# A change to a kernel

A Trainium2 kernel in raw Bass. Each change is traced through the code before it is run; then its result is given, and at the end why.

## The inputs

From the reference program:

~~~python
D_MODEL = 1024
BATCH = 1
SEQ = 256
DEPTH = 2
N_MIXERS = 3
EPS = 1e-6
RET_HEADS = 4
RET_QK_DIM = D_MODEL // RET_HEADS
RET_V_DIM = 2 * RET_QK_DIM
RET_CHUNK = 128
RET_ROPE_BASE = 10000.0
RET_IN = 2 * RET_HEADS * RET_QK_DIM + 2 * RET_HEADS * RET_V_DIM
GM_CHUNK = 128
GM_FFN = 6 * D_MODEL
GM_HALF = GM_FFN // 2
GM_GROUPS = 4
GM_GROUP_DIM = GM_HALF // GM_GROUPS
GRID_W = 64
NA_HEADS = 32
NA_HEAD_DIM = D_MODEL // NA_HEADS
NA_WIN_ROWS = 8
NA_WIN_COLS = 16
N_GROUPS = 4
EXPERTS_PER_GROUP = 4
N_EXPERTS = N_GROUPS * EXPERTS_PER_GROUP
TOP_K = 2
D_EXPERT = 512
kernel_name = 'hybrid_retention_gmlp_natten_grouped_moe_encoder'
_drawn_inputs = setup_inputs
def setup_inputs(seed: int = 0) -> dict:
    key = jax.random.key(seed)
    ks = jax.random.split(key, 24)
    f32 = jnp.float32
    n_ret = len(range(0, DEPTH, N_MIXERS))
    n_gm = len(range(1, DEPTH, N_MIXERS))
    n_na = len(range(2, DEPTH, N_MIXERS))
    def nrm(k, shape, scale):
        return jax.random.normal(k, shape, f32) * scale
    base_logit = np.log(2.0 ** (5.0 + np.arange(RET_HEADS)) - 1.0).astype(np.float32)
    return {
        'x': nrm(ks[0], (BATCH, SEQ, D_MODEL), 1.0),
        'c': nrm(ks[1], (BATCH, D_MODEL), 1.0),
        'norm_g': 1.0 + nrm(ks[2], (DEPTH, 2, D_MODEL), 0.02),
        'final_g': 1.0 + nrm(ks[3], (D_MODEL,), 0.02),
        'w_ada': nrm(ks[4], (DEPTH, D_MODEL, 6 * D_MODEL), 0.5 * D_MODEL ** -0.5),
        'b_ada': nrm(ks[5], (DEPTH, 6 * D_MODEL), 0.02),
        'ret_w_in': nrm(ks[6], (n_ret, D_MODEL, RET_IN), D_MODEL ** -0.5),
        'ret_decay_logit': jnp.asarray(base_logit)[None, None, :] + nrm(ks[7], (n_ret, 2, RET_HEADS), 0.1),
        'ret_w_out': nrm(ks[8], (n_ret, RET_HEADS * RET_V_DIM, D_MODEL), (RET_HEADS * RET_V_DIM) ** -0.5),
        'gm_w_in': nrm(ks[9], (n_gm, D_MODEL, GM_FFN), D_MODEL ** -0.5),
        'gm_ln_g': 1.0 + nrm(ks[10], (n_gm, GM_HALF), 0.02),
        'gm_ln_b': nrm(ks[11], (n_gm, GM_HALF), 0.02),
        'gm_w_s': nrm(ks[12], (n_gm, GM_GROUPS, GM_CHUNK, GM_CHUNK), GM_CHUNK ** -0.5),
        'gm_b_s': 1.0 + nrm(ks[13], (n_gm, GM_GROUPS, GM_CHUNK), 0.1),
        'gm_w_out': nrm(ks[14], (n_gm, GM_HALF, D_MODEL), GM_HALF ** -0.5),
        'na_w_qkv': nrm(ks[15], (n_na, D_MODEL, 3 * D_MODEL), D_MODEL ** -0.5),
        'na_rpb': nrm(ks[16], (n_na, NA_HEADS, 2 * NA_WIN_ROWS - 1, 2 * NA_WIN_COLS - 1), 0.05),
        'na_w_out': nrm(ks[17], (n_na, D_MODEL, D_MODEL), D_MODEL ** -0.5),
        'router_w': nrm(ks[18], (D_MODEL, N_EXPERTS), D_MODEL ** -0.5),
        'router_b': nrm(ks[19], (N_EXPERTS,), 0.01),
        'moe_w_gate_up': nrm(ks[20], (DEPTH, N_EXPERTS, D_MODEL, 2 * D_EXPERT), D_MODEL ** -0.5),
        'moe_w_down': nrm(ks[21], (DEPTH, N_EXPERTS, D_EXPERT, D_MODEL), D_EXPERT ** -0.5),
    }
def setup_inputs(seed=0):
    import zlib
    import numpy as np
    out = dict(_drawn_inputs(seed))
    spreads = {}
    factors = {}
    for name, (base, spread) in spreads.items():
        noise = np.random.default_rng([zlib.crc32(name.encode()), seed]).standard_normal(out[name].shape)
        drawn = base * np.exp(spread * noise) if base else spread * noise
        out[name] = __import__('jax').numpy.asarray(drawn.astype(out[name].dtype))
    for name, factor in factors.items():
        out[name] = (out[name] * factor).astype(out[name].dtype)
    return out
~~~

## The kernel

This version passes the check below. Parts that the changes do not touch are left out, as marked.

~~~python
from contextlib import ExitStack
import concourse.bass as bass
from concourse import mybir
F32 = mybir.dt.float32
F32R = mybir.dt.float32r
I32 = mybir.dt.int32
ALU = mybir.AluOpType
ACT = mybir.ActivationFunctionType
AX_X = mybir.AxisListType.X
P = 128
D = 1024
SEQ = 256
TT = SEQ // P
KC = D // P
EPS = 1e-6
HEADS = 4
V_DIM = 512
QK_SCALE = (D // HEADS) ** -0.5
GM_HALF = 3072
GM_GROUPS = 4
GROUPS = 4
PER_GROUP = 4
N_EXPERTS = GROUPS * PER_GROUP
D_EXPERT = 512
COLS = 1024
GRAN = 2 * COLS
RING = 6
SPLIT = 3
LEAD = SPLIT - 1
# ... lines 30 to 36 left out
for _name, _n in (("c", KC), ("b_ada", 2 * 6 * KC), ("norm_g", 2 * 2 * KC), ("router_w", KC * N_EXPERTS),
                  ("router_b", N_EXPERTS), ("decay", 2 * HEADS), ("ln_g", GM_HALF // P), ("ln_b", GM_HALF // P)):
    SMALL[_name] = (_at, _n)
# ... lines 40 to 77 stand in the diff
                 gate_bias: bass.AP, final_g: bass.AP, mix_w: bass.AP, mix_b: bass.AP, out: bass.AP):
    with ExitStack() as ctx:
        def sb(name, shape, dt=F32):
# ... lines 81 to 83 left out
        ring = sb("ring", [P, RING, 2, COLS])
        w_high = sb("w_high", [P, SPLIT, 2, COLS], F32R)
        w_low = sb("w_low", [P, SPLIT, 2, COLS], F32R)
        ada_acc = sb("ada_acc", [P, 2, COLS])
# ... lines 88 to 99 left out
        area = sb("area", [P, 8192])
        ones = sb("ones", [P, P])
        mod = sb("mod", [P, 2, 4, KC])
        c_act = sb("c_act", [P, KC])
# ... lines 104 to 114 left out
        over_f = sb("over_f", [P, 16])
        over_i = sb("over_i", [1, 2], I32)
        done_mark = sb("done_mark", [P, 4])
# ... lines 118 to 123 stand in the diff
        b_ada = small_of("b_ada").rearrange("p (l w k) -> p l w k", l=2, w=6)
        norm_g = small_of("norm_g").rearrange("p (l w k) -> p l w k", l=2, w=2)
        router_w = small_of("router_w").rearrange("p (k e) -> p k e", k=KC)
        router_b = small_of("router_b")
        decay_logit = small_of("decay")
        ln_g, ln_b = small_of("ln_g"), small_of("ln_b")
        qk = area[:, 0:4096].rearrange("p (w h c n) -> p w h c n", w=2, h=HEADS, c=2)
        ret_g = area[:, 0:4096].rearrange("p (t n) -> p t n", t=TT)
        v = area[:, 4096:8192].rearrange("p (t n) -> p t n", t=TT)
        dist = area[:, 4096:5120].rearrange("p (w n) -> p w n", w=2)
        rot = area[:, 5120:7168].rearrange("p (b w n) -> p b w n", b=2, w=2)
# ... lines 135 to 139 left out
        mix_bs = area[:, 6656:7168].rearrange("p (g n) -> p g n", g=GM_GROUPS)
        mix_rows = area[:, 7168:7680].rearrange("p (g n) -> p g n", g=GM_GROUPS)
        mix_add = area[:, 7680:8192].rearrange("p (b n) -> p b n", b=2)
# ... lines 143 to 148 left out
        x_in_s, small_s, const_s, decay_s = sem("x_landed"), sem("small_landed"), sem("const_landed"), sem("decay_landed")
        row_s = [sem(f"row_landed{i}") for i in range(5)]
        mix_s = sem("mix_landed")
# ... lines 152 to 155 left out
        mod_summed, mod_stored = sem("mod_summed"), sem("mod_stored")
# ... lines 157 to 159 left out
        group_act, group_dve = sem("group_act"), sem("group_dve")
        dve_chain, act_chain, pool_chain = sem("dve_chain"), sem("act_chain"), sem("pool_chain")
        rot_ready, rot_done = sem("rot_ready"), sem("rot_done")
# ... lines 163 to 167 left out
        mixed_done, mix_rows_done, mix_rows_s, mix_add_s = sem("mixed_done"), sem("mix_rows_done"), sem("mix_rows_s"), sem("mix_add_s")
        mix_scaled = sem("mix_scaled")
        z_ready = sem("z_ready")
# ... lines 171 to 184 left out
        def split_high(act, m, loops=0):
            n = N_OF[m]
            wait_landed(act, n, loops)
            if m >= SPLIT:
                act.wait_ge(w_used, loops * MOE_GRAN + m - SPLIT + 1)
            act.copy(w_high[:, m % SPLIT], ring[:, n % RING]).then_inc(high_ready, 1)
        def split_low(dve, m, loops=0):
            n = N_OF[m]
            dve.wait_ge(high_ready, loops * MOE_GRAN + m + 1)
            dve.tensor_tensor(w_low[:, m % SPLIT], ring[:, n % RING], w_high[:, m % SPLIT].bitcast(F32),
                              ALU.subtract).then_inc(low_ready, 1)
        @block.sync
        def _(sp):
# ... lines 198 to 223 left out
            sp.dma_start(const[:, :], const_in).then_inc(const_s, 16)
            sp.dma_start(area[:, 4096:5120], decay_in).then_inc(decay_s, 16)
# ... lines 226 to 233 left out
            sp.dma_start(rows[:, GATE_ROW[1, G2], :], gate_bias[3:4, :].to_broadcast([P, D])).then_inc(row_s[3], 16)
# ... lines 235 to 239 left out
            sp.dma_start(area[:, 6144:6656], mix_w).then_inc(mix_s, 16)
            sp.dma_start(area[:, 6656:7168], mix_b).then_inc(mix_s, 16)
# ... lines 242 to 253 left out
        def _(pe):
            def sum_mod(job, bank):
                pe.wait_ge(ada_dve, 4 * job + 4)
                pe.wait_ge(ada_pool, 3 * job + 3)
# ... lines 258 to 269 stand in the diff
                pe.wait_ge(xn_ready, 2 * stage + 2)
                for k in range(KC):
                    for t in range(TT):
                        last = pe.transpose(ps[:, k // 2, (k % 2) * SEQ + t * P:(k % 2) * SEQ + (t + 1) * P],
                                            xn[:, t, k * P:(k + 1) * P], ident)
                    if k % 2:
                        last.then_inc(xn_turned, 1)
            def dense_rows(m, act_high, act_low, bank, first, last_one, loops=0):
# ... lines 278 to 293 left out
            def dense_cols(m, bank, first):
                k0 = 2 * (m % 4)
                pe.wait_ge(low_ready, m + 1)
                for kc in range(2):
                    for cc in range(8):
                        for i, (w, a) in enumerate(((w_high, h_high), (w_high, h_low), (w_low, h_high))):
                            ins = pe.matmul(ps[:, bank + cc // 2, (cc % 2) * SEQ:(cc % 2 + 1) * SEQ],
                                            w[:, m % SPLIT, kc, cc * P:(cc + 1) * P], a[:, k0 + kc, :],
                                            start=(first and kc == 0 and i == 0 and cc % 2 == 0), stop=False,
# ... lines 303 to 306 left out
                return (lambda kc, t: h_high[:, k0 + kc, t * P:(t + 1) * P]), (lambda kc, t: h_low[:, k0 + kc, t * P:(t + 1) * P])
            def rows_of_piece(b):
# ... lines 309 to 324 stand in the diff
                if i in (3, 4):
                    pe.wait_ge(prob_ready, 2 * (i - 2))
                begin()
# ... lines 328 to 337 stand in the diff
                            for h in (2 * (i - 2), 2 * (i - 2) + 1):
                                for jt in range(TT):
                                    for c in range(2):
                                        last = pe.matmul(ps[:, 4 - bank + 2 + h % 2, jt * SEQ:(jt + 1) * SEQ],
                                                         qk[:, 1, h, c, jt * P:(jt + 1) * P], qk[:, 0, h, c, :],
                                                         start=(c == 0), stop=(c == 1))
                                last.then_inc(scores_done, 1)
                    if i < 2:
                        last = dense_cols(m, bank, j == 0)
                    else:
                        last = dense_rows(m, *rows_of_h(m), bank, True, j == 3)
                    last.then_inc(w_used, 1)
            for h in range(HEADS):
                pe.wait_ge(prob_ready, h + 1)
# ... lines 352 to 358 stand in the diff
                for t in range(TT):
                    for jt in range(TT):
                        last = pe.matmul(ps[:, 2 * h + t, :], prob[:, h, jt * SEQ + t * P:jt * SEQ + (t + 1) * P],
                                         v[:, jt, h * V_DIM:(h + 1) * V_DIM], start=(jt == 0), stop=(jt == 1))
                last.then_inc(o_done, 1)
            def turn_gated(kp):
                for c in range(2):
                    for t in range(TT):
                        last = pe.transpose(ps[:, 4 + kp % 2, c * SEQ + t * P:c * SEQ + (t + 1) * P],
                                            ret_g[:, t, (2 * kp + c) * P:(2 * kp + c + 1) * P], ident)
                last.then_inc(turned, 1)
            pe.wait_ge(o_gated, 2 * HEADS)
            turn_gated(0)
            turn_gated(1)
# ... lines 373 to 382 stand in the diff
                    turn_gated(kp + 2)
            def gather(layer, g, g_next):
# ... lines 385 to 389 left out
                for t in range(TT):
                    last = pe.matmul(ps[:, 2, 0:PER_GROUP], sel[:, t, :], own_gates[:, t, :], start=(t == 0), stop=(t == 1))
                last.then_inc(gather_done, 1)
# ... lines 393 to 398 stand in the diff
                for t in range(TT):
                    for k in range(KC):
                        last = pe.matmul(ps[:, 4, t * N_EXPERTS:(t + 1) * N_EXPERTS], h_all[:, k, t * P:(t + 1) * P],
                                         router_w[:, k, :], start=(k == 0), stop=(k == KC - 1))
                last.then_inc(logits_done, 1)
# ... lines 404 to 407 left out
                pe.matmul(ps[:, 5, GROUPS:2 * GROUPS], ones[:, :], members[:, 0:GROUPS], start=False, stop=True)\
                    .then_inc(place_done, 1)
                pe.wait_ge(route_ready, layer + 1)
                for t in range(TT):
# ... lines 412 to 417 stand in the diff
                    began = {}
                    def up(e, j, s):
                        m = m0 + s
                        pe.wait_ge(low_ready, g * MOE_GRAN + (m + 1))
                        for kc in range(2):
                            k = 2 * j + kc
                            for i, (a, w) in enumerate(((h_high, w_high), (h_high, w_low), (h_low, w_high))):
                                for h in range(2):
                                    last = pe.matmul(ps[:, 2 * (e % 2) + h, :], a[:, k, 0:P],
                                                     w[:, m % SPLIT, kc, h * 512:(h + 1) * 512],
                                                     start=(k == 0 and i == 0), stop=(k == KC - 1 and i == 2))
                        last.then_inc(w_used, 1)
                    def turn_hid(e):
                        pe.wait_ge(hid_ready, g * PER_GROUP + (N_EXPERTS * layer + e + 1))
                        for f in range(4):
                            last = pe.transpose(ps[:, 6, f * P:(f + 1) * P], hid[:, e % 2, f * P:(f + 1) * P], ident)
                        last.then_inc(hid_turned, 1)
                    def down(e, j, s):
# ... lines 436 to 439 left out
                        for kc in range(2):
                            f = 2 * j + kc
                            for i, (a, w) in enumerate(((piece_high, w_high), (piece_high, w_low), (piece_low, w_high))):
                                for h in range(2):
                                    last = pe.matmul(ps[:, 4 + h, :], a[:, e % 2, f * P:(f + 1) * P],
                                                     w[:, m % SPLIT, kc, h * 512:(h + 1) * 512],
                                                     start=(e == 0 and f == 0 and i == 0), stop=(e == 3 and f == 3 and i == 2))
                        last.then_inc(w_used, 1)
                    for s, (e, kind, j) in enumerate(MOE_ORDER):
# ... lines 449 to 456 left out
                        if s == 4:
                            turn_hid(0)
                            for t in range(TT):
                                last = pe.transpose(ps[:, 7, t * P:(t + 1) * P], sel[:, t, :], ident)
# ... lines 461 to 476 left out
                with pe.If(flag > 0):
                    n_w = 0
                    for e in range(PER_GROUP):
                        for j in range(4):
                            n_w += 1
                            pe.wait_ge(o["w"], 16 * n_w)
                            for kc in range(2):
                                k = 2 * j + kc
                                for h in range(2):
                                    last = pe.matmul(ps[:, h, :], gathered[:, k, :], over_w[:, kc, h * 512:(h + 1) * 512],
                                                     start=(k == 0), stop=(k == KC - 1))
                            last.then_inc(o["used"], 1)
                        pe.wait_ge(o["hid"], e + 1)
                        for f in range(4):
                            last = pe.transpose(ps[:, 6, f * P:(f + 1) * P], hid[:, 0, f * P:(f + 1) * P], ident)
                        last.then_inc(o["turned"], 1)
                        pe.wait_ge(o["t_act"], e + 1)
                        for j in range(2):
                            n_w += 1
                            pe.wait_ge(o["w"], 16 * n_w)
                            for kc in range(2):
                                f = 2 * j + kc
                                for h in range(2):
                                    last = pe.matmul(ps[:, 4 + h, :], hid[:, 1, f * P:(f + 1) * P], over_w[:, kc, h * 512:(h + 1) * 512],
                                                     start=(e == 0 and f == 0), stop=(e == 3 and f == 3))
                            last.then_inc(o["used"], 1)
                    for t in range(TT):
                        last = pe.transpose(ps[:, 7, t * P:(t + 1) * P], sel[:, t, :], ident)
                    last.then_inc(o["sel_turned"], 1)
                    pe.wait_ge(o["y"], 2)
                    pe.wait_ge(o["sel_t"], 1)
                    for i, bank in enumerate((6, 7, 2, 3)):
                        pe.matmul(ps[:, bank, :], sel_t[:, (i // 2) * P:(i // 2 + 1) * P], y_slots[:, (i % 2) * 512:(i % 2 + 1) * 512],
                                  start=True, stop=True).then_inc(o["scattered"], 1)
            experts(0)
            turn_xn(2)
            pe.wait_ge(h_low_s, 2)
            for i in range(3):
# ... lines 515 to 529 stand in the diff
            last.then_inc(mix_rows_done, 1)
            pe.wait_ge(mix_rows_s, 1)
            for i in range(3):
                for j in range(4):
# ... lines 534 to 539 stand in the diff
                    pe.wait_ge(group_act, 4 * i + b + 10)
                    for c in (2 * b, 2 * b + 1):
                        ch = 8 * i + c
                        for t in range(TT):
                            last = pe.matmul(ps[:, 4 + b, (c % 2) * SEQ + t * P:(c % 2) * SEQ + (t + 1) * P],
                                             gv[:, t, ch * P:(ch + 1) * P], mix_ws[:, ch * P // (GM_HALF // GM_GROUPS), :],
                                             start=True, stop=True)
                    last.then_inc(mixed_done, 1)
                if i == 0:
                    pe.wait_ge(group_act, 9)
# ... lines 550 to 555 stand in the diff
        @block.scalar
        def _(act):
            chain = [0]
            def square_and_root(stage):
                for t in range(TT):
                    act.activation(xn[:, t, :], x[:, t, :], ACT.Square, accum_out=ssq[:, t:t + 1]).then_inc(squares_done, 1)
                act.wait_ge(squares_done, 2 * stage + 2)
# ... lines 563 to 569 stand in the diff
                                         scale=mod[:, layer, which + 1, k:k + 1], bias=mod[:, layer, which, k:k + 1])
                ins.then_inc(h_act, 1)
                if to_split:
                    act.wait_ge(h_act, stage + 1)
                    act.copy(h_high[:, 0:4, :], tmp[:, 0:4, :]).then_inc(h_high_s, 1)
                    act.wait_ge(h_dve, stage + 1)
                    act.copy(h_high[:, 4:8, :], tmp[:, 4:8, :]).then_inc(h_high_s, 1)
            def scale_ada(job, kp):
# ... lines 578 to 586 stand in the diff
                if m in ADA_WITH:
                    scale_ada(*ADA_WITH[m])
            act.wait_ge(small_s, 16)
            act.activation(c_act[:, :], small_of("c"), ACT.Silu).then_inc(c_ready, 1)
# ... lines 591 to 597 left out
            act.activation(lg[:, 1, :], lg[:, 0, :], ACT.Exp, scale=-1.0).then_inc(act_chain, 1)
# ... lines 599 to 605 left out
            for i in range(6):
# ... lines 607 to 612 left out
                if i < 2:
                    act.sem_inc(group_act, 1)
                    continue
                act.wait_ge(w_used, 4 * i + 4)
                bank = 4 * (i % 2)
                if i >= 4:
                    act.wait_ge(prob_ready, HEADS)
# ... lines 620 to 626 left out
                ins.then_inc(group_act, 1)
# ... lines 628 to 634 left out
            act.wait_ge(o_squares, 2 * HEADS)
            act.activation(std[:, :], ssq[:, :], ACT.Sqrt, scale=1.0 / V_DIM, bias=eps[:, :]).then_inc(o_std, 1)
            def piece_up(n, bank):
                act.wait_ge(turned, n + 1)
                act.copy(piece_high[:, n % 2, :], ps[:, bank, :]).then_inc(piece_high_s, 1)
# ... lines 640 to 656 stand in the diff
                        ins = act.activation(gathered[:, k, :], ps[:, 0, k * P:(k + 1) * P], ACT.Identity,
                                             scale=mod[:, layer, 3, k:k + 1], bias=mod[:, layer, 2, k:k + 1])
# ... lines 659 to 663 left out
                with act.Fori(0, GROUPS) as g:
                    for s in range(MOE_GRAN):
                        split_high(act, m0 + s + LEAD, g)
                        if s in (3, 7, 13, 19):
                            e = {3: 0, 7: 1, 13: 2, 19: 3}[s]
                            act.wait_ge(w_used, g * MOE_GRAN + (m0 + s + 1))
# ... lines 670 to 674 left out
                        if s == 4:
                            act.wait_ge(sel_turned, g + (GROUPS * layer + 1))
                            act.copy(sel_t[:, :], ps[:, 7, 0:SEQ]).then_inc(sel_t_s, 1)
                        if s == 21:
                            gathered_up(g + 1)
                    act.wait_ge(w_used, (g + 1) * MOE_GRAN + m0)
# ... lines 681 to 685 left out
                with act.If(flag > 0):
                    n_w = 0
                    def load(e, kind, j):
# ... lines 689 to 693 left out
                        act.dma_start(area[:, 6144:8192], stream[group * MOE_GRAN + at]).then_inc(o["w"], 16)
# ... lines 695 to 710 left out
            for i in range(3):
# ... lines 712 to 720 left out
                ins.then_inc(group_act, 1)
# ... lines 722 to 725 left out
            for i in range(3):
# ... lines 727 to 729 left out
                if i >= 1:
                    act.wait_ge(z_ready, 8 * i)
                for b in range(4):
                    act.activation(u_t[:, 2 * b:2 * b + 2, :], ps[:, 4 + b, :].rearrange("p (k n) -> p k n", k=2),
                                   ACT.Gelu).then_inc(group_act, 1)
                for kp in range(4):
                    act.wait_ge(z_ready, 8 * i + 2 * kp + 2)
# ... lines 737 to 740 left out
                    step(M_GM + 12 + 8 * i + 4 + kp + LEAD)
            experts(1)
            act.wait_ge(x_ready, 4)
            square_and_root(4)
# ... lines 745 to 756 stand in the diff
            pool.wait_ge(decay_s, 16)
            pool.wait_ge(lg_ready, 3)
            pool.wait_ge(xn_turned, 4)
            back = scratch[:, 0, :]
            for h in range(HEADS):
                pool.tensor_scalar(prob[:, h, :], dist[:, 0, :], lg[:, 5, h:h + 1], None, ALU.mult).then_inc(pool_chain, 1)
                pool.tensor_scalar(back, dist[:, 1, :], lg[:, 5, HEADS + h:HEADS + h + 1], None, ALU.mult).then_inc(pool_chain, 1)
# ... lines 764 to 792 stand in the diff
            def link(ins):
                links[0] += 1
                ins.then_inc(dve_chain, 1)
                dve.wait_ge(dve_chain, links[0])
            def add_ada(job, kp):
# ... lines 798 to 806 stand in the diff
                    dve.wait_ge(ada_dve, 4 * job + kp)
                    dve.scalar_tensor_tensor(acc, ring[:, n % RING, 0, :], c, acc, ALU.mult, ALU.add).then_inc(ada_dve, 1)
            def step(m):
                split_low(dve, m)
                if m in ADA_WITH:
                    add_ada(*ADA_WITH[m])
            def store_mod(job, bank):
                layer, which = JOBS[job]
                dve.wait_ge(mod_summed, job + 1)
                if (layer, which) in GATE_ROW:
                    r = GATE_ROW[layer, which]
                    dve.wait_ge(row_s[2 * layer + (which == G2)], 16)
                    for h in range(2):
                        ins = dve.tensor_tensor(rows[:, r, h * 512:(h + 1) * 512], ps[:, bank + h, :],
                                                rows[:, r, h * 512:(h + 1) * 512], ALU.add)
                    ins.then_inc(mod_stored, 1)
                    return
                to = mod[:, layer, {SH1: 0, SC1: 1, SH2: 2, SC2: 3}[which], :]
                if which in (SH1, SH2):
                    dve.tensor_tensor(to, ps[:, bank, 0:KC], b_ada[:, layer, which, :], ALU.add).then_inc(mod_stored, 1)
                else:
                    link(dve.scalar_tensor_tensor(to, ps[:, bank, 0:KC], 1.0, b_ada[:, layer, which, :], ALU.add, ALU.add))
                    dve.tensor_tensor(to, to, norm_g[:, layer, which // 3, :], ALU.mult).then_inc(mod_stored, 1)
            def scale_x(stage):
                dve.wait_ge(std_ready, stage + 1)
                link(dve.reciprocal(rstd[:, 0:TT], std[:, 0:TT]))
                for t in range(TT):
# ... lines 834 to 840 stand in the diff
                                            mod[:, layer, which + 1, k:k + 1], mod[:, layer, which, k:k + 1], ALU.mult, ALU.add)
                ins.then_inc(h_dve, 1)
                if to_split:
                    for half in range(2):
                        dve.wait_ge(h_high_s, stage + half + 1)
                        ks = slice(4 * half, 4 * half + 4)
                        ins = dve.tensor_tensor(h_low[:, ks, :], tmp[:, ks, :], h_high[:, ks, :].bitcast(F32), ALU.subtract)
                    ins.then_inc(h_low_s, 1)
            def add_output(n, row):
                dve.wait_ge(w_used, (M_RET_OUT + 8, M_GM + 36)[n])
# ... lines 851 to 866 left out
            dve.tensor_scalar(lg[:, 2, :], lg[:, 1, :], 1.0, None, ALU.add).then_inc(lg_ready, 1)
# ... lines 868 to 880 left out
            dve.tensor_tensor(lg[:, 5, :], lg[:, 4, :], lg[:, 3, :], ALU.subtract).then_inc(lg_ready, 1)
# ... lines 882 to 884 left out
            step(1)
            def probs(i):
                for h in (2 * (i - 2), 2 * (i - 2) + 1):
                    dve.wait_ge(scores_done, h + 1)
                    dve.wait_ge(decay_ready, h + 1)
                    dve.scalar_tensor_tensor(prob[:, h, :], ps[:, 4 - 4 * (i % 2) + 2 + h % 2, :], QK_SCALE, prob[:, h, :],
                                             ALU.mult, ALU.mult).then_inc(prob_ready, 1)
            for i in range(6):
# ... lines 893 to 899 stand in the diff
                dve.wait_ge(w_used, 4 * i + 4)
                if i == 0:
                    dve.wait_ge(h_low_s, 1)
                if i < 2:
                    for h in range(HEADS):
                        n = HEADS * i + h
                        if n >= 2:
                            dve.wait_ge(rot_done, n - 1)
# ... lines 908 to 911 left out
                        ins.then_inc(rot_ready, 1)
                    dve.wait_ge(rot_ready, HEADS * i + HEADS)
                    dve.sem_inc(group_dve, 1)
                elif i < 4:
                    if i == 2:
                        dve.wait_ge(rot_done, 2 * HEADS)
# ... lines 918 to 924 left out
            dve.wait_ge(group_act, 6)
            link(dve.reciprocal(rstd[:, :], std[:, :]))
            for h in range(HEADS):
                for t in range(TT):
                    n = 2 * h + t
                    part = ret_g[:, t, h * V_DIM:(h + 1) * V_DIM]
                    dve.scalar_tensor_tensor(part, ps[:, n, :], rstd[:, n:n + 1], part, ALU.mult, ALU.mult).then_inc(o_gated, 1)
            def piece_down(n, bank):
                dve.wait_ge(piece_high_s, n + 1)
                dve.tensor_tensor(piece_low[:, n % 2, :], ps[:, bank, :], piece_high[:, n % 2, :].bitcast(F32), ALU.subtract)\
                   .then_inc(piece_low_s, 1)
# ... lines 936 to 946 stand in the diff
                    return rt[:, i, 0:n]
                def quads(i):
# ... lines 949 to 1015 left out
                link(dve.tensor_reduce(over_f[:, 8:9], over_f[:, 0:GROUPS], AX_X, ALU.add))
                link(dve.scalar_tensor_tensor(over_f[:, 5:6], over_f[:, 3:4], 3.0, over_f[:, 1:2], ALU.mult, ALU.add))
                link(dve.scalar_tensor_tensor(over_f[:, 9:10], over_f[:, 2:3], 2.0, over_f[:, 5:6], ALU.mult, ALU.add))
                link(dve.tensor_copy(over_i[:, :], over_f[0:1, 8:10]))
                dve.memset(done_mark[:, 2:3], 0.0).then_inc(over_known, 1)
            def experts(layer):
# ... lines 1022 to 1030 stand in the diff
                        ins = dve.tensor_scalar(sel[:, t, :], iota, slot_of[:, t, bass.ds(g, 1)], None, ALU.is_equal)
                    ins.then_inc(sel_ready, 1)
                def gathered_down(g):
                    dve.wait_ge(gather_done, g + (5 * layer + 1))
                    dve.tensor_copy(slot_gates[:, :], ps[:, 2, 0:PER_GROUP])
                    for k in range(4, 8):
                        ins = dve.tensor_scalar(gathered[:, k, :], ps[:, 1, (k - 4) * P:(k - 3) * P],
                                                mod[:, layer, 3, k:k + 1], mod[:, layer, 2, k:k + 1], ALU.mult, ALU.add)
# ... lines 1039 to 1044 left out
                with dve.Fori(0, GROUPS) as g:
                    for s in range(MOE_GRAN):
                        split_low(dve, m0 + s + LEAD, g)
                        if s in (3, 7, 13, 19):
                            e = {3: 0, 7: 1, 13: 2, 19: 3}[s]
                            dve.wait_ge(silu_done, g * PER_GROUP + (N_EXPERTS * layer + e + 1))
                            dve.scalar_tensor_tensor(hid[:, e % 2, :], hid[:, e % 2, :], slot_gates[:, e:e + 1],
                                                     ps[:, 2 * (e % 2) + 1, :], ALU.mult, ALU.mult).then_inc(hid_ready, 1)
                        if s in (4, 10, 16, 20):
                            e = {4: 0, 10: 1, 16: 2, 20: 3}[s]
                            dve.wait_ge(hid_high, g * PER_GROUP + (N_EXPERTS * layer + e + 1))
                            dve.tensor_tensor(piece_low[:, e % 2, :], ps[:, 6, :], piece_high[:, e % 2, :].bitcast(F32),
                                              ALU.subtract).then_inc(hid_low, 1)
# ... lines 1058 to 1062 left out
                    dve.wait_ge(w_used, (g + 1) * MOE_GRAN + m0)
# ... lines 1064 to 1074 left out
                with dve.If(flag > 0):
                    for e in range(PER_GROUP):
                        dve.wait_ge(o["silu"], e + 1)
                        dve.scalar_tensor_tensor(hid[:, 0, :], hid[:, 0, :], slot_gates[:, e:e + 1], ps[:, 1, :],
                                                 ALU.mult, ALU.mult).then_inc(o["hid"], 1)
                    dve.wait_ge(o["sel_turned"], 1)
                    dve.tensor_copy(y_slots[:, 512:1024], ps[:, 5, :]).then_inc(o["y"], 1)
                    for i, bank in enumerate((6, 7, 2, 3)):
# ... lines 1083 to 1087 left out
                        dve.tensor_tensor(x[:, t, cols], x[:, t, cols], scratch[:, i % 2, :], ALU.add)
                dve.drain().then_inc(x_ready, 1)
            experts(0)
            scale_x(2)
            h_of(2, h_all, True)
# ... lines 1093 to 1100 stand in the diff
                        ins = dve.bn_stats(bn[:, t, 2 * i + h, :], gv[:, t, i * COLS + h * 512:i * COLS + (h + 1) * 512])
            link(ins)
            for t in range(TT):
# ... lines 1104 to 1106 left out
            dve.tensor_copy(mix_rows, ps[:, 4, :].rearrange("p (g n) -> p g n", g=GM_GROUPS)).then_inc(mix_rows_s, 1)
# ... lines 1108 to 1114 left out
            for i in range(3):
                for j in range(2 if i == 0 else 0, 4):
                    step(M_GM + 12 + 8 * i + j + LEAD)
                for kp in range(4):
                    dve.wait_ge(mixed_done, 4 * i + kp + 1)
                    for c in (2 * kp, 2 * kp + 1):
                        ch = 8 * i + c
                        half = slice((c % 2) * SEQ, (c % 2 + 1) * SEQ)
                        tmp = scratch[:, c % 2, 0:SEQ]
                        dve.wait_ge(mix_add_s, ch + 1)
                        added = mix_add[:, (ch // 2) % 2, (ch % 2) * P:(ch % 2 + 1) * P].unsqueeze(1).to_broadcast([P, TT, P])
                        link(dve.scalar_tensor_tensor(tmp.rearrange("p (t n) -> p t n", t=TT),
                                                      ps[:, 4 + kp, half].rearrange("p (t n) -> p t n", t=TT),
                                                      ln_g[:, ch:ch + 1], added, ALU.mult, ALU.add))
                        dve.tensor_tensor(u_t[:, c, :], u_t[:, c, :], tmp, ALU.mult).then_inc(z_ready, 1)
                    dve.wait_ge(piece_high_s, 8 + 4 * i + kp + 1)
# ... lines 1131 to 1136 stand in the diff
            link(dve.reciprocal(rstd[:, 0:TT], std[:, 0:TT]))
            dve.wait_ge(row_s[4], 16)
            for t in range(TT):
                dve.scalar_tensor_tensor(xn[:, t, :], x[:, t, :], rstd[:, t:t + 1], rows[:, FINAL_ROW, :], ALU.mult, ALU.mult)\
# ... lines 1141 to 1146 left out
def kernel(**inputs):
# ... lines 1148 to 1151 left out
    ada = [_granules(inp["w_ada"][layer]) for layer in range(2)]
    ret_in, ret_out = _granules(inp["ret_w_in"][0]), _granules(inp["ret_w_out"][0])
    gm_in, gm_out = _granules(inp["gm_w_in"][0]), _granules(inp["gm_w_out"][0])
    dense = [ret_in[i, j] for i in range(6) for j in range(4)] + [ret_out[0, j] for j in range(8)]
# ... lines 1156 to 1201 left out
~~~

## The check

Each version is built for the chip and then run in the instruction-level simulator with its race detector on. The run must end, and the outputs must be finite and agree with the reference within bounds. A version can fail by a data race, a semaphore race, a deadlock, NaN or inf, wrong values, a read of memory that it has not written, or a refusal by the build. The simulator fills memory that was never written with NaN and refuses most reads of bytes that still belong to an earlier tile.

## Change 1, to the kernel above

~~~diff
--- before.py
+++ after.py
@@ -40,38 +40,38 @@
     _at += _n
 SMALL_N = _at
 def stream_plan():
-    plan = [("ada", job, kp) for job in (0, 1) for kp in range(4)]
+    plan = []
     m = 0
-    def dense(n, jobs=()):
+    def ada(jobs):
+        return [("ada", job, kp) for job in jobs for kp in range(4)]
+    def dense(n, parts=(), first=0):
         nonlocal m
-        parts = [("ada", job, kp) for job in jobs for kp in range(4)]
         for i in range(n):
-            if i < len(parts):
-                plan.append(parts[i])
+            if i >= first and (i - first) % 2 == 0 and (i - first) // 2 < len(parts):
+                plan.append(parts[(i - first) // 2])
             plan.append(("dense", m))
             m += 1
-        assert len(parts) <= n
-    dense(24, (2, 3, 4, 5, 6, 7))
-    dense(8, (8, 9))
+        assert first + 2 * len(parts) <= n
+    plan += ada((0, 1))
+    dense(24 + 8, ada((2, 3, 4, 5)))
+    plan += ada((6, 7))
     dense(4 * MOE_GRAN)
-    dense(4)
-    dense(8, (10, 11))
-    dense(3 * 8)
+    dense(12 + 3 * 8, ada((8, 9, 10, 11)), first=4)
     dense(4 * MOE_GRAN)
     dense(LEAD)
     return plan
+M_MOE0 = 24 + 8
 PLAN = stream_plan()
 N_GRAN = len(PLAN)
 N_OF = {p[1]: n for n, p in enumerate(PLAN) if p[0] == "dense"}
 ADA_OF = {(p[1], p[2]): n for n, p in enumerate(PLAN) if p[0] == "ada"}
-ADA_WITH = {p[1]: PLAN[n - 1][1:] for n, p in enumerate(PLAN) if p[0] == "dense" and PLAN[n - 1][0] == "ada" and p[1] > 0}
-ADA_WITH[0] = PLAN[N_OF[0] - 1][1:]
+ADA_WITH = {p[1]: PLAN[n - 1][1:] for n, p in enumerate(PLAN) if p[0] == "dense" and PLAN[n - 1][0] == "ada" and p[1] != M_MOE0}
 M_RET_OUT = 24
 M_MOE = (32, 32 + 96 + 36)
 M_GM = 32 + 96
 assert MOE_GRAN % RING == 0 and MOE_GRAN % SPLIT == 0
 SH1, SC1, G1, SH2, SC2, G2 = range(6)
-JOBS = [(0, SH1), (0, SC1), (0, G1), (0, SH2), (0, SC2), (0, G2), (1, SH1), (1, SC1), (1, G1), (1, SH2), (1, SC2), (1, G2)]
+JOBS = [(layer, which) for layer in range(2) for which in (SH1, SC1, G1, SH2, SC2, G2)]
 GATE_ROW = {(0, G1): 0, (0, G2): 1, (1, G1): 2, (1, G2): 0}
 FINAL_ROW = 1
 def trunk_kernel(nc: bass.Bass, stream: bass.AP, x_in: bass.AP, small_in: bass.AP, const_in: bass.AP, decay_in: bass.AP,
@@ -118,6 +118,8 @@
         ps = ctx.enter_context(nc.psum_tensor("ps", [P, 8, 512], F32))
         ident, upper, iota = (const[:, i * P:(i + 1) * P] for i in range(3))
         cos, sin = (const[:, 3 * P + i * SEQ:3 * P + (i + 1) * SEQ] for i in range(2))
+        def acc_of(job):
+            return area[:, 0:2 * COLS].rearrange("p (w n) -> p w n", w=2) if job == 1 else ada_acc
         def small_of(name):
             a, n = SMALL[name]
             return small[:, a:a + n]
@@ -258,12 +260,12 @@
                 if JOBS[job] in GATE_ROW:
                     for h in range(2):
                         for part in range(2):
-                            last = pe.matmul(ps[:, bank + h, :], ones[:, :], ada_acc[:, part, h * 512:(h + 1) * 512],
+                            last = pe.matmul(ps[:, bank + h, :], ones[:, :], acc_of(job)[:, part, h * 512:(h + 1) * 512],
                                              start=(part == 0), stop=(part == 1))
                 else:
                     for k in range(KC):
                         for part in range(2):
-                            last = pe.matmul(ps[:, bank, k:k + 1], ada_acc[:, part, k * P:(k + 1) * P], ones[:, 0:1],
+                            last = pe.matmul(ps[:, bank, k:k + 1], acc_of(job)[:, part, k * P:(k + 1) * P], ones[:, 0:1],
                                              start=(part == 0), stop=(part == 1))
                 last.then_inc(mod_summed, 1)
             def turn_xn(stage):
@@ -309,16 +311,16 @@
                 return ((lambda kc, t: piece_high[:, b, kc * SEQ + t * P:kc * SEQ + (t + 1) * P]),
                         (lambda kc, t: piece_low[:, b, kc * SEQ + t * P:kc * SEQ + (t + 1) * P]))
             pe.wait_ge(set_up, 1)
+            pe.wait_ge(const_s, 16)
+            turn_xn(0)
             sum_mod(0, 4)
             sum_mod(1, 5)
-            pe.wait_ge(const_s, 16)
-            turn_xn(0)
             pe.wait_ge(h_low_s, 1)
             pe.wait_ge(mod_stored, 2)
             for i in range(6):
                 bank = 4 * (i % 2)
-                if i >= 1:
-                    pe.wait_ge(mod_stored, i + 2)
+                if i in (2, 4):
+                    pe.wait_ge(mod_stored, i // 2 + 2)
                 if i >= 2:
                     pe.wait_ge(group_act, i - 1)
                     pe.wait_ge(group_dve, i - 1)
@@ -328,10 +330,11 @@
                 for j in range(4):
                     m = 4 * i + j
                     if j == 3:
-                        if i >= 1:
+                        if i % 2 or i == 2:
                             pe.wait_ge(group_act, i)
                             pe.wait_ge(group_dve, i)
-                        sum_mod(2 + i, 4 - bank)
+                        if i % 2:
+                            sum_mod(2 + i // 2, 4 - bank)
                         if i in (2, 3):
                             if i == 2:
                                 pe.wait_ge(rot_done, 2 * HEADS)
@@ -352,7 +355,7 @@
                 if h == 0:
                     pe.wait_ge(group_act, 5)
                     pe.wait_ge(group_dve, 5)
-                    pe.wait_ge(mod_stored, 8)
+                    pe.wait_ge(mod_stored, 5)
                 if h == 2:
                     pe.wait_ge(group_act, 6)
                     pe.wait_ge(group_dve, 6)
@@ -373,10 +376,8 @@
             begin()
             for kp in range(8):
                 m = M_RET_OUT + kp
-                if kp % 4 == 3:
-                    if kp == 7:
-                        pe.wait_ge(mod_stored, 9)
-                    sum_mod(8 + kp // 4, 6)
+                if kp == 7:
+                    sum_mod(5, 6)
                 pe.wait_ge(piece_low_s, kp + 1)
                 dense_rows(m, *rows_of_piece(kp % 2), 0, True, kp == 7).then_inc(w_used, 1)
                 if kp + 2 < 8:
@@ -393,6 +394,9 @@
             def experts(layer):
                 m0 = M_MOE[layer]
                 stage = 2 * layer + 1
+                if layer == 0:
+                    pe.wait_ge(mod_stored, 6)
+                    sum_mod(6, 7)
                 turn_xn(stage)
                 pe.wait_ge(h_act, stage + 1)
                 pe.wait_ge(h_dve, stage + 1)
@@ -412,6 +416,9 @@
                     last = pe.matmul(ps[:, 6, 0:GROUPS], ones[:, :], rt[:, 1, t * GROUPS:(t + 1) * GROUPS],
                                      start=(t == 0), stop=(t == 1))
                 last.then_inc(over_counted, 1)
+                if layer == 0:
+                    pe.wait_ge(mod_stored, 7)
+                    sum_mod(7, 7)
                 gather(layer, 0, 0)
                 with pe.Fori(0, GROUPS) as g:
                     grp = lambda base: g + base
@@ -515,15 +522,14 @@
                 bank = 4 * (i % 2)
                 if i == 2:
                     pe.wait_ge(group_act, 7)
-                    pe.wait_ge(mod_stored, 11)
                 begin()
                 for j in range(4):
                     m = M_GM + 4 * i + j
-                    if j == 3 and i >= 1:
-                        pe.wait_ge(group_act, 6 + i)
-                        sum_mod(9 + i, 4 - bank)
+                    if j == 3 and i == 2:
+                        pe.wait_ge(group_act, 8)
+                        sum_mod(8, 4)
                     dense_rows(m, *rows_of_h(m), bank, True, j == 3).then_inc(w_used, 1)
-            pe.wait_ge(mod_stored, 12)
+            pe.wait_ge(mod_stored, 9)
             pe.wait_ge(mix_s, 32)
             for g in range(GM_GROUPS):
                 last = pe.matmul(ps[:, 4, g * P:(g + 1) * P], ones[:, :], mix_ws[:, g, :], start=True, stop=True)
@@ -534,6 +540,7 @@
                     m = M_GM + 12 + 8 * i + j
                     if i >= 1 and j == 0:
                         pe.wait_ge(z_ready, 8 * i)
+                        pe.wait_ge(mod_stored, 9 + i)
                     dense_cols(m, 4, j == 0).then_inc(w_used, 1)
                 pe.wait_ge(gv_ready, 2)
                 for b in range(4):
@@ -550,6 +557,8 @@
                     begin()
                 for kp in range(4):
                     m = M_GM + 12 + 8 * i + 4 + kp
+                    if kp == 3:
+                        sum_mod(9 + i, 4)
                     pe.wait_ge(piece_low_s, 8 + 4 * i + kp + 1)
                     dense_rows(m, *rows_of_piece(kp % 2), 0, True, False).then_inc(w_used, 1)
             experts(1)
@@ -563,7 +572,7 @@
                 act.activation(std[:, 0:TT], ssq[:, 0:TT], ACT.Sqrt, scale=1.0 / D, bias=eps[:, :]).then_inc(std_ready, 1)
             def h_of(stage, tmp, to_split):
                 layer, which = stage // 2, 2 * (stage % 2)
-                act.wait_ge(mod_stored, (2, 5, 8, 10)[stage])
+                act.wait_ge(mod_stored, (2, 5, 8, 11)[stage])
                 for k in range(4):
                     act.wait_ge(xn_turned, 4 * stage + k // 2 + 1)
                     ins = act.activation(tmp[:, k, :], ps[:, k // 2, (k % 2) * SEQ:(k % 2 + 1) * SEQ], ACT.Identity,
@@ -578,9 +587,9 @@
                 n = ADA_OF[job, kp]
                 wait_landed(act, n)
                 rows_w = ring[:, n % RING, 1, :]
-                if kp == 0 and job:
+                if kp == 0 and job >= 2:
                     act.wait_ge(mod_summed, job)
-                act.activation(rows_w if kp else ada_acc[:, 1, :], rows_w, ACT.Copy, scale=c_act[:, 2 * kp + 1:2 * kp + 2])\
+                act.activation(rows_w if kp else acc_of(job)[:, 1, :], rows_w, ACT.Copy, scale=c_act[:, 2 * kp + 1:2 * kp + 2])\
                    .then_inc(ada_scaled, 1)
             def step(m):
                 split_high(act, m)
@@ -640,17 +649,29 @@
             piece_up(0, 4)
             piece_up(1, 5)
             for kp in range(8):
-                step(M_RET_OUT + kp + LEAD)
+                if kp + LEAD < 8:
+                    step(M_RET_OUT + kp + LEAD)
                 if kp + 2 < 8:
                     piece_up(kp + 2, 4 + kp % 2)
             def experts(layer):
                 m0 = M_MOE[layer]
                 stage = 2 * layer + 1
+                if layer == 0:
+                    for kp in range(4):
+                        scale_ada(6, kp)
                 act.wait_ge(x_ready, 2 * layer + 1)
                 square_and_root(stage)
+                if layer == 0:
+                    scale_ada(7, 0)
+                    scale_ada(7, 1)
                 h_of(stage, h_all, False)
                 act.wait_ge(logits_done, layer + 1)
                 act.activation(rt[:, 15, :], ps[:, 4, 0:TT * N_EXPERTS], ACT.Sigmoid).then_inc(scores_ready, 1)
+                if layer == 0:
+                    scale_ada(7, 2)
+                    scale_ada(7, 3)
+                    for m in range(m0, m0 + LEAD):
+                        split_high(act, m)
                 def gathered_up(g):
                     act.wait_ge(gather_done, g + (5 * layer + 1))
                     for k in range(4):
@@ -745,12 +766,23 @@
         @block.gpsimd
         def _(pool):
             def add_ada(job, kp):
-                acc = ada_acc[:, 1, :]
+                acc = acc_of(job)[:, 1, :]
                 pool.wait_ge(ada_scaled, 4 * job + kp + 1)
                 if kp:
                     if 3 * job + kp > 1:
                         pool.wait_ge(ada_pool, 3 * job + kp - 1)
                     pool.tensor_tensor(acc, acc, ring[:, ADA_OF[job, kp] % RING, 1, :], ALU.add).then_inc(ada_pool, 1)
+            def mix_rows_plus_bias(first, last):
+                pool.wait_ge(mix_rows_s, 1)
+                pool.wait_ge(mix_s, 32)
+                for ch in range(first, last):
+                    g = ch * P // (GM_HALF // GM_GROUPS)
+                    if ch >= 4:
+                        pool.wait_ge(z_ready, ch - 3)
+                    to = mix_add[:, (ch // 2) % 2, (ch % 2) * P:(ch % 2 + 1) * P]
+                    pool.tensor_scalar(to, mix_rows[:, g, :], ln_b[:, ch:ch + 1], None, ALU.mult).then_inc(mix_scaled, 1)
+                    pool.wait_ge(mix_scaled, ch + 1)
+                    pool.tensor_tensor(to, to, mix_bs[:, g, :], ALU.add).then_inc(mix_add_s, 1)
             for job in range(2):
                 for kp in range(4):
                     add_ada(job, kp)
@@ -764,29 +796,24 @@
                 pool.wait_ge(pool_chain, 2 * h + 2)
                 pool.tensor_tensor(prob[:, h, :], prob[:, h, :], back, ALU.add).then_inc(dist_ready, 1)
                 pool.wait_ge(dist_ready, h + 1)
-            for job in (2, 3):
+            for w in range(2):
+                for kp in (2 * w, 2 * w + 1):
+                    add_ada(2, kp)
+                for h in range(HEADS):
+                    n = HEADS * w + h
+                    pool.wait_ge(rot_ready, n + 1)
+                    pool.tensor_tensor(qk[:, w, h, 0, :], rot[:, h % 2, 0, 0:SEQ], rot[:, h % 2, 1, SEQ:], ALU.subtract)
+                    pool.tensor_tensor(qk[:, w, h, 1, :], rot[:, h % 2, 1, 0:SEQ], rot[:, h % 2, 0, SEQ:], ALU.add)\
+                        .then_inc(rot_done, 1)
+            for job in range(3, 12):
                 for kp in range(4):
                     add_ada(job, kp)
-                for h in range(HEADS):
-                    n = HEADS * (job - 2) + h
-                    pool.wait_ge(rot_ready, n + 1)
-                    pool.tensor_tensor(qk[:, job - 2, h, 0, :], rot[:, h % 2, 0, 0:SEQ], rot[:, h % 2, 1, SEQ:], ALU.subtract)
-                    pool.tensor_tensor(qk[:, job - 2, h, 1, :], rot[:, h % 2, 1, 0:SEQ], rot[:, h % 2, 0, SEQ:], ALU.add)\
-                        .then_inc(rot_done, 1)
-            for job in range(4, 12):
-                for kp in range(4):
-                    add_ada(job, kp)
-                if job == 11:
-                    pool.wait_ge(mix_rows_s, 1)
-                    pool.wait_ge(mix_s, 32)
-                    for ch in range(GM_HALF // P):
-                        g = ch * P // (GM_HALF // GM_GROUPS)
-                        if ch >= 4:
-                            pool.wait_ge(z_ready, ch - 3)
-                        to = mix_add[:, (ch // 2) % 2, (ch % 2) * P:(ch % 2 + 1) * P]
-                        pool.tensor_scalar(to, mix_rows[:, g, :], ln_b[:, ch:ch + 1], None, ALU.mult).then_inc(mix_scaled, 1)
-                        pool.wait_ge(mix_scaled, ch + 1)
-                        pool.tensor_tensor(to, to, mix_bs[:, g, :], ALU.add).then_inc(mix_add_s, 1)
+                    if (job, kp) == (9, 0):
+                        mix_rows_plus_bias(0, 8)
+                    if (job, kp) == (10, 0):
+                        mix_rows_plus_bias(8, 16)
+                    if (job, kp) == (11, 0):
+                        mix_rows_plus_bias(16, 24)
         @block.vector
         def _(dve):
             links = [0]
@@ -798,9 +825,9 @@
                 n = ADA_OF[job, kp]
                 wait_landed(dve, n)
                 c = c_act[:, 2 * kp:2 * kp + 1]
-                acc = ada_acc[:, 0, :]
+                acc = acc_of(job)[:, 0, :]
                 if kp == 0:
-                    if job:
+                    if job >= 2:
                         dve.wait_ge(mod_summed, job)
                     dve.tensor_scalar(acc, ring[:, n % RING, 0, :], c, None, ALU.mult).then_inc(ada_dve, 1)
                 else:
@@ -834,7 +861,7 @@
                     dve.tensor_scalar(xn[:, t, :], x[:, t, :], rstd[:, t:t + 1], None, ALU.mult).then_inc(xn_ready, 1)
             def h_of(stage, tmp, to_split):
                 layer, which = stage // 2, 2 * (stage % 2)
-                dve.wait_ge(mod_stored, (2, 5, 8, 10)[stage])
+                dve.wait_ge(mod_stored, (2, 5, 8, 11)[stage])
                 for k in range(4, 8):
                     dve.wait_ge(xn_turned, 4 * stage + k // 2 + 1)
                     ins = dve.tensor_scalar(tmp[:, k, :], ps[:, k // 2, (k % 2) * SEQ:(k % 2 + 1) * SEQ],
@@ -893,7 +920,8 @@
                 for j in range(4):
                     step(4 * i + j + LEAD)
                     if j == 3:
-                        store_mod(2 + i, 4 - 4 * (i % 2))
+                        if i % 2:
+                            store_mod(2 + i // 2, 4 - 4 * (i % 2))
                         if i in (2, 3):
                             probs(i)
                 bank = 4 * (i % 2)
@@ -936,11 +964,14 @@
             piece_down(0, 4)
             piece_down(1, 5)
             for kp in range(8):
-                step(M_RET_OUT + kp + LEAD)
-                if kp % 4 == 3:
-                    store_mod(8 + kp // 4, 6)
+                if kp + LEAD < 8:
+                    step(M_RET_OUT + kp + LEAD)
+                if kp == 7:
+                    store_mod(5, 6)
                 if kp + 2 < 8:
                     piece_down(kp + 2, 4 + kp % 2)
+            for kp in range(4):
+                add_ada(6, kp)
             add_output(0, GATE_ROW[0, G1])
             def route(layer):
                 def r(i, n=TT * N_EXPERTS):
@@ -1022,9 +1053,21 @@
                 m0 = M_MOE[layer]
                 stage = 2 * layer + 1
                 row = GATE_ROW[layer, G2]
+                if layer == 0:
+                    for kp in range(2):
+                        add_ada(7, kp)
                 scale_x(stage)
+                if layer == 0:
+                    store_mod(6, 7)
+                    add_ada(7, 2)
                 h_of(stage, h_all, False)
+                if layer == 0:
+                    add_ada(7, 3)
                 route(layer)
+                if layer == 0:
+                    store_mod(7, 7)
+                    for m in range(m0, m0 + LEAD):
+                        split_low(dve, m)
                 dve.memset(done_mark[:, 3:4], 0.0).then_inc(banks_free, 1)
                 def choose(g, count):
                     for t in range(TT):
@@ -1093,8 +1136,8 @@
             for i in range(3):
                 for j in range(4):
                     step(M_GM + 4 * i + j + LEAD)
-                if i >= 1:
-                    store_mod(9 + i, 4 - 4 * (i % 2))
+                if i == 2:
+                    store_mod(8, 4)
                 dve.wait_ge(group_act, 7 + i)
                 for t in range(TT):
                     for h in range(2):
@@ -1131,6 +1174,7 @@
                     dve.tensor_tensor(piece_low[:, kp % 2, :], u_t[:, 2 * kp:2 * kp + 2, :].rearrange("p k n -> p (k n)"),
                                       piece_high[:, kp % 2, :].bitcast(F32), ALU.subtract).then_inc(piece_low_s, 1)
                     step(M_GM + 12 + 8 * i + 4 + kp + LEAD)
+                store_mod(9 + i, 4)
             add_output(1, GATE_ROW[1, G1])
             experts(1)
             dve.wait_ge(std_ready, 5)
~~~

### Trace

1. Hunks in diff order.
 - `stream_plan`: ada granules sit before every second dense granule; jobs 6 and 7 come before dense 32, and jobs 8 to 11 before dense 132, 134 … 162. `JOBS` is renumbered.
 - `acc_of`: job 1 accumulates in `area[:, 0:2048]`.
 - PE: `turn_xn(0)` moves first; `sum_mod` placements, banks and `mod_stored` counts change.
 - Act and DVE: `scale_ada`/`add_ada` for jobs 6 and 7 move into `experts(0)`, with explicit splits of dense 32 and 33; `store_mod` calls move.
 - Pool: the rope work is interleaved with job 2; `mix_rows_plus_bias` is cut into three parts after (9,0), (10,0) and (11,0).

2. New accumulator. Does `area[:, 0:2048]` clash with `qk[:, 0]`, which covers the same columns? Pool writes `qk` after `rot_ready`. DVE gives `rot_ready` after `w_used >= 4`, and PE issues those dense matmuls after `sum_mod(1, 5)`. The Trainium skill's TensorE page says matmuls start and complete in program order, so the sum has been read by then. Job 2 returns to `ada_acc` behind `mod_summed >= 2`. Closed.

3. `turn_xn(0)` ahead of the two sums: banks 0 to 3 against 4 and 5, disjoint. It needs `xn_ready >= 2`. Whether DVE calls `scale_x(0)` before `store_mod(0, …)` is in left-out lines, so it stays open.

4. Retention loop. Job 2 stands at m = 0, 2, 4, 6, and job 3 starts at m = 8. At i = 1, DVE `step(8)` waits `mod_summed >= 3`. PE gives that at i = 1, j = 3 after `ada_dve >= 12` (`step(6)`) and `ada_pool >= 9`. Pool reaches (2,3) after the first four rotations, which DVE produced at i = 0. The sum goes to banks 0 and 1 after `group_act`/`group_dve >= 1`, and i = 2 waits `mod_stored >= 3`. Job 3 at i = 3 goes to bank 0, with i = 4 waiting `mod_stored >= 4`. Job 4 at i = 5 is followed by `mod_stored >= 5` before the retention outputs. All ordered.

5. Output projection and `experts(0)`. Job 5 lands at m = 24 … 30 and is summed at kp = 7 in banks 6 and 7; `turn_gated` uses 4 and 5. Job 6 goes to bank 7 behind `mod_stored >= 6`, job 7 to bank 7 behind `mod_stored >= 7`. DVE `add_ada(7, 0)` waits `mod_summed >= 7`, and PE reaches that sum without needing anything later from DVE. `h_of(1)` needs 5 stored jobs, `h_of(2)` 8: jobs 6 and 7 are (1,SH1) and (1,SC1). Dense 32 and 33 are split explicitly and excluded from `ADA_WITH`. The MoE loop takes m = 34 … 129 with no ada between. Closed.

6. gMLP input, m = 128 … 139. Job 8 stands at 132, 134, 136, 138. At i = 2, `step(140)` waits `mod_summed >= 9`; PE gives it at j = 3, after `step(138)`, into banks 4 and 5 after `group_act >= 8`. The following bank 4 matmul waits `mod_stored >= 9`. Closed.

7. gMLP second phase: the plan order. With `first=4`, part k precedes dense 128 + 4 + 2k, so (9,0) is before 140, (9,1) before 142, (9,2) before 144 and (9,3) before 146. Let (9,1) have index x: d142 is x+1, d143 x+2, (9,2) x+3, d144 x+4, d145 x+5, (9,3) x+6, d146 x+7. `RING = 6`, so (9,3) occupies the very slot of (9,1).

8. Who empties that slot? Pool reads `ring[:, ADA_OF[9, 1] % RING, 1, :]` in `add_ada(9, 1)`. Under the new order Pool does `add_ada(9, 0)`, then all of `mix_rows_plus_bias(0, 8)`, and only then `add_ada(9, 1)`. Can Pool finish the eight channels early? `if ch >= 4: pool.wait_ge(z_ready, ch - 3)` gives ch 4: 1, ch 5: 2, ch 6: 3, ch 7: 4. So (9,1) cannot be consumed before `z_ready` has reached 4.

9. Where does `z_ready` come from? Only DVE's tensor_tensor into `u_t`, two per kp. At i = 0, kp = 0, channels 0 and 1 bring it to 2, letting Pool through ch 4 and 5; Pool then stands at ch 6 waiting for 3. DVE goes on with `piece_low` and, still inside kp = 0, `step(M_GM + 12 + 8 * i + 4 + kp + LEAD)` = 128 + 12 + 4 + 0 + 2 = 146. Channel 2 comes in kp = 1, behind that step.

10. Can `step(146)` finish with Pool standing there? `split_low(146)` waits for `high_ready`, hence Act's landed wait for d146. Then `ADA_WITH[146]` is (9,3), and `add_ada(9, 3)` does `wait_landed(dve, n)` for the granule at x+6. That load must overwrite the slot of (9,1), whose second half Pool has not read. The refill waits of the SP queue are left out, but a refill that keeps Pool's operand intact must wait for (9,1) to be consumed; otherwise it would overwrite unread data.

11. The cycle: Pool ch 6 needs `z_ready` 3; DVE needs kp = 0's `step(146)` finished; that needs (9,3) landed; that needs the slot of (9,1) free; that needs Pool past ch 7. Does another engine break it? Act sits in the same `step(146)`. PE can go no further than dense 145 and never increments `z_ready`. The old order had Pool finish every job before the mix rows, so no ring slot waited for Pool behind `z_ready`.

12. Remaining places: `sum_mod(9 + i, 4)` at kp = 3 and the `mod_stored >= 9 + i` wait pair up, and `h_of(3)`'s 11 covers jobs 8 to 10. These come after the stop.

13. Forecast: the run should stand still in the gMLP second phase at i = 0, kp = 0, with Pool waiting for `z_ready` 3 and DVE/Act waiting for the granules at dense 146. It depends on no timing. The only way round is a refill that ignores Pool, which would be a data race instead; the unseen `scale_x(0)` order could only bring an earlier deadlock.

Verdict before the run: it deadlocks (chance of passing: 5 in 100).

### Result

The version deadlocked.

~~~text
DeadlockException: Deadlock detected!
simulate(): machine quiescent with 10 timeline(s) still parked — deadlock:
  Core 0: DVE waits for ACT, ACT waits for SP, SP waits for PL, PL waits for DVE.
  The program has branches, so an instruction said to be still to come may never run.
  Core 0: DVE is stuck at I-7298 (TensorTensor, kernel.py:196): high_ready (Sem116) is 146 and must be >= 147. ACT I-5661 (TensorCopy, kernel.py:192) would add 1, but comes 1 instruction after I-5660, where ACT is stuck; 43 more instructions would add to it.
  Core 0: ACT is stuck at I-5660 (EventSemaphore, just before kernel.py:192): landed0 (Sem100) is 496 and must be >= 512. SP I-555 (DMACopy, kernel.py:213) would add 16, but comes 1 instruction after I-553, where SP is stuck; 12 more instructions would add to it.
  Core 0: SP is stuck at I-553 (DMACopy, kernel.py:213): ada_pool (Sem120) is 27 and must be >= 28. PL I-6407 (TensorTensor, kernel.py:774) would add 1, but comes 5 instructions after I-6398, where PL is stuck; 8 more instructions would add to it.
  Core 0: PL is stuck at I-6398 (TensorScalarPtr, kernel.py:783): z_ready (Sem164) is 2 and must be >= 3. DVE I-7306 (TensorTensor, kernel.py:1172) w
~~~

## Trying a fix

Steps 8 to 11 found it. The message, cut in Pool's line, shows Pool at z_ready 2 of 3, SP at ada_pool 27 of 28, Act at landed0 496 of 512, DVE at high_ready 146 of 147. Two channels per granule mend all three calls.

~~~diff
--- before.py
+++ after.py
@@ -809,10 +809,7 @@
                 for kp in range(4):
                     add_ada(job, kp)
-                    if (job, kp) == (9, 0):
-                        mix_rows_plus_bias(0, 8)
-                    if (job, kp) == (10, 0):
-                        mix_rows_plus_bias(8, 16)
-                    if (job, kp) == (11, 0):
-                        mix_rows_plus_bias(16, 24)
+                    if job >= 9:
+                        first = 2 * (4 * (job - 9) + kp)
+                        mix_rows_plus_bias(first, first + 2)
         @block.vector
         def _(dve):
~~~

(9,1) and (9,2) are now consumed with at most channels 0 to 3 before them, which need no z_ready. Channels 4 and 5 need z_ready 2, which kp = 0 supplies; (9,3) follows before sum_mod(9, 4), which step(148) needs. Each later i repeats this eight channels on, and the 24 channels come out complete. The risk is a race or wrong value in the second phase or experts(1), hidden until now by the stop. Chance of passing: 80 in 100.

The patched version passed the check.

The run confirms that the stop is gone and that no fault stood behind it in the simulator; the patched version was not run on a chip. The patch cures the fault: two channels follow each ada granule of jobs 9 to 11. It keeps the interleaving that the change wanted and gives up only its cut into three blocks of eight; in each block the last six channels (2 to 7, 10 to 15 and 18 to 23) now stand behind later granules. The code shows no other place to mend.

## Why change 1 failed

The rule is in the code: each engine works in order, and Pool must free a ring slot before DVE's next step needs the granule loaded into it. Pool may therefore not stand, ahead of that slot's read, at a `z_ready` count that DVE raises only behind that step. The earlier kernel was protected because all twelve jobs preceded the rows.

A chip would hang too (not run): the Trainium skill's hang page names unsatisfiable semaphore waits as a cause.

The trace in hindsight. Steps 8 to 11 decided it, and the run bore them out. Step 10's inference about the left-out refill wait is settled by SP's line of the message, which waits on `ada_pool`.

Step 1 errs twice, without effect on the verdict: `JOBS` is not renumbered, since the new expression gives the same twelve entries in the same order, and DVE's `add_ada(6, kp)` calls stand before `add_output(0, GATE_ROW[0, G1])`, outside `experts(0)`.

Step 3's doubt about `scale_x(0)`, in left-out lines, is settled: the run went past that point. The places that step 12 set aside as coming after the stop were reached by the patched version, which passed.

To carry over. When work that waits on a later consumer is slipped between the steps of an engine that frees ring slots, check that the consumer's progress up to the awaited count needs no load into a slot which that engine frees only after the wait, remembering that the loading queue issues in order.
